# A change to a kernel

A Trainium2 kernel in raw Bass. Each change is traced through the code before it is run; then its result is given, and at the end why.

## The inputs

From the reference program:

~~~python
D_MODEL = 1024
BATCH = 1
SEQ = 512
DEPTH = 1
CHUNK = 64
N_MEM = 256
MIX_WIDTH = D_MODEL
M_WIDTH = MIX_WIDTH // 2
M_HEADS = 4
M_HDIM = M_WIDTH // M_HEADS
M_CONV = 4
F_BIAS_LO = 3.0
F_BIAS_HI = 6.0
R_WIDTH = MIX_WIDTH - M_WIDTH
R_HDIM = 64
R_HEADS = R_WIDTH // R_HDIM
R_DECAY_LORA = 64
R_AAA_LORA = 64
R_GATE_LORA = 160
DECAY_SCALE = math.exp(-0.5)
X_HEADS = 4
X_HDIM = D_MODEL // X_HEADS
D_FF = 2816
FFN_CONV = 3
NORM_EPS = 1e-6
GN_EPS = 64e-5
M_COLS = 4 * M_WIDTH + 2 * M_HEADS
R_COLS = 3 * R_WIDTH + R_DECAY_LORA + R_AAA_LORA + R_GATE_LORA
IN_COLS = M_COLS + R_COLS
MEM_LEN = 256
ROPE_THETA = 500000.0
EPS = 1e-6
NEG = -1e30
Q_BLOCK = 128
N_BRANCH = 3
BRANCH_WIDTH = 512
A_HEADS = 8
A_HEAD_DIM = 64
A_ROT = A_HEAD_DIM // 4
IDX_HEADS = 8
IDX_DIM = 64
IDX_ROT = IDX_DIM // 4
TOPK_MAX = 256
B_HEADS = 8
B_NOPE = 64
B_ROPE = 32
B_VDIM = 64
B_QK = B_NOPE + B_ROPE
B_Q_RANK = 384
B_KV_RANK = 256
M_HEAD_DIM = 128
_drawn_inputs = setup_inputs
def setup_inputs(seed=0):
    out = dict(first_inputs(seed))
    for name, value in second_inputs(seed + 1).items():
        if name != "x":
            out[name + "_2"] = value
    return out
def setup_inputs(seed=0):
    import zlib
    import numpy as np
    out = dict(_drawn_inputs(seed))
    spreads = {}
    factors = {'norm_mix': 2.811,
     'm_conv_b': 7.819,
     'm_norm_g': 6.73,
     'r_a0': 3.293,
     'r_kk': 8.0,
     'r_gn_g': 7.506,
     'r_gn_b': 6.72,
     'norm_x': 8.0,
     'norm_mem': 8.0,
     'norm_ffn': 3.866,
     'f_conv_b': 5.644,
     'norm_final': 2.756,
     'g_norm_2': 7.951,
     'g_qn_a_2': 8.0,
     'g_kn_a_2': 8.0,
     'g_cq_2': 8.0,
     'g_ckv_2': 8.0,
     'g_qn_b_2': 8.0,
     'g_kn_b_2': 8.0,
     'g_mem_2': 8.0,
     'g_qn_m_2': 8.0,
     'g_kn_m_2': 8.0}
    for name, (base, spread) in spreads.items():
        noise = np.random.default_rng([zlib.crc32(name.encode()), seed]).standard_normal(out[name].shape)
        drawn = base * np.exp(spread * noise) if base else spread * noise
        out[name] = __import__('jax').numpy.asarray(drawn.astype(out[name].dtype))
    for name, factor in factors.items():
        out[name] = (out[name] * factor).astype(out[name].dtype)
    return out
~~~

## The kernel

This version passes the check below. Parts that the changes do not touch are left out, as marked.

~~~python
import math
from contextlib import ExitStack, contextmanager
import numpy as np
import concourse.bass as bass
from concourse import mybir
F32 = mybir.dt.float32
F32R = mybir.dt.float32r
I32 = mybir.dt.int32
ALU = mybir.AluOpType
ACT = mybir.ActivationFunctionType
AX = mybir.AxisListType.X
P = 128
S = 512
D = 1024
DT = D // P
ST = S // P
MEM = 256
# ... lines 18 to 21 left out
MW, MH, MHD = 512, 4, 128
RW, RH, RHD = 512, 8, 64
CH = 64
NCH = S // CH
PAIRS = RW // P
# ... lines 27 to 43 left out
SLOT = 1024
# ... lines 45 to 49 left out
def padded(blocks, before=0):
# ... lines 51 to 54 left out
    def feats(name, mat, col, width, rows=D, step=P):
        for c in range(0, width, step):
            plan.append((name, feature_tile(mat, col + c, min(step, width - c), rows)))
    def toks(name, mat, col, rows=D, width=512):
# ... lines 59 to 114 left out
def vector_table(inputs):
    cols = []
    def put(name, vec, size=P, start=0):
        vec = np.asarray(vec).reshape(-1)
        VECTORS[name] = len(cols)
        for r in range(0, len(vec), size):
            c = np.zeros(P, np.float32)
            part = vec[r:r + size]
# ... lines 123 to 183 left out
class Counter:
    def __init__(self, sem):
        self.sem, self.base, self.total = sem, 0, 0
    def inc(self):
        self.total += 1
        return self.sem, 1
    def ge(self, n):
        return self.sem, self.base + n
    def all(self):
        return self.sem, self.base + self.total
class Kernel:
    def __init__(self, nc, ctx):
        self.nc, self.ctx, self.counters, self.names = nc, ctx, {}, 0
        self.small = 0
        self.dumped = False
# ... lines 199 to 203 left out
    def stage(self):
        with self.nc.Block() as block:
            yield block
        for s in self.counters.values():
            s.base += s.total
            s.total = 0
    def sbuf(self, ctx, name, shape, dt=F32):
        return ctx.enter_context(self.nc.sbuf_tensor(name, shape, dt))
    def fresh(self, name):
        self.names = self.names + 1
        return f"{name}_{self.names}"
    def const(self, name, rows=P):
        at, n = self.const_at[name]
        return self.consts[0:rows, at:at + n]
    def vec(self, name, tile=0, rows=P):
        c = VECTORS[name] + tile
        return self.vecs[0:rows, c:c + 1]
    def slot(self, t):
        return self.parts[:, t % PARTS, 0, :], self.parts[:, t % PARTS, 1, :]
    def prefetch(self, sp, used_at_end):
# ... lines 224 to 232 left out
    def split_high(self, act, upto):
        while self.split_h < min(len(self.plan), upto):
# ... lines 235 to 238 left out
            self.nc.scalar.copy(self.parts[:, t % PARTS, 0, 0:w], self.ring[:, t % SLOTS, 0:w]).then_inc(self.high_ready, 1)
            self.split_h += 1
    def split_low(self, pool, upto):
        while self.split_l < min(len(self.plan), upto):
            t, w = self.split_l, block_width(self.plan[self.split_l][1])
            pool.wait_ge(self.high_ready, t + 1)
            self.nc.gpsimd.tensor_tensor(self.parts[:, t % PARTS, 1, 0:w], self.ring[:, t % SLOTS, 0:w],
                                         self.parts[:, t % PARTS, 0, 0:w].bitcast(F32), ALU.subtract).then_inc(self.low_ready, 1)
            self.split_l += 1
    def prefetch_split(self, sp):
        self.split_at_end = max(self.split_at_end, self.split_l)
        self.prefetch(sp, self.used_before)
    def load_small(self, sp, dst, src):
        sp.dma_start(dst, src).then_inc(self.small_landed, 16)
        self.small += 16
    def small_load(self):
        return self.small_landed, self.small
    def tile_ready(self, t):
        return self.low_ready, t + 1
class Halves:
    def __init__(self, hi, lo):
        self.hi, self.lo = hi, lo
# ... lines 261 to 269 left out
class Chain:
    def __init__(self, eng, count):
        self.eng, self.count = eng, count
    def __call__(self, ins):
        ins.then_inc(*self.count.inc())
        self.eng.wait_ge(*self.count.all())
def feature_major(x, ktiles=DT, n=S):
    def emit(k, pe, t0, bank, arriving=None):
# ... lines 278 to 289 left out
class Job:
    def __init__(self, name, emit, engine, take, tiles=1):
        self.name, self.emit, self.engine, self.take, self.tiles = name, emit, engine, take, tiles
def project(k, jobs, arriving=None, before=None, after=None, banks=8):
# ... lines 294 to 300 left out
    with k.stage() as block:
        @block.sync
        def _(sp):
            if before:
                before(sp)
            k.prefetch(sp, k.used)
            if after:
                after(sp)
        @block.tensor
        def _(pe):
            if arriving:
                arriving.pe(pe)
            for i, (job, (t0, t1)) in enumerate(zip(jobs, slots)):
# ... lines 314 to 316 left out
                if i >= banks:
                    pe.wait_ge(*taken[jobs[i - banks].engine].ge(nth[i - banks]))
# ... lines 319 to 328 left out
        def _(act):
            if arriving:
                if slots[0][0]:
                    k.split_high(act, slots[0][0] + LEAD)
                arriving.act(act)
            take_out(act, "act")
        @block.vector
        def _(dve):
            if arriving:
                arriving.dve(dve)
            take_out(dve, "dve")
        @block.gpsimd
        def _(pool):
            if arriving:
                if slots[0][0]:
                    k.split_low(pool, slots[0][0] + LEAD)
                arriving.pool(pool)
            k.split_low(pool, k.used + LEAD)
class Background:
    def __init__(self, k, jobs):
        self.k, self.jobs, self.first = k, jobs, k.used
        self.pe_at = self.act_at = 0
        self.alone = len(jobs)
        self.taken = k.taken_in_background
        k.taken_in_background += len(jobs)
    def bank(self, i):
        return (i - self.alone) % 7 if i >= self.alone else 7
    def pe(self, pe, steps):
        k = self.k
        for at in range(self.pe_at, min(self.pe_at + steps, DT * len(self.jobs))):
            i, kt = divmod(at, DT)
            t = self.first + i
            if kt == 0:
                assert k.plan[t][0] == self.jobs[i][0]
                pe.wait_ge(*k.tile_ready(t))
                before = [j for j in range(i) if self.bank(j) == self.bank(i)]
                if before:
                    pe.wait_ge(k.background_taken, self.taken + before[-1] + 1)
# ... lines 367 to 373 left out
    def take(self, act, i):
        act.wait_ge(self.k.tile_used, self.first + i + 1)
        self.k.nc.scalar.copy(self.jobs[i][1], self.k.banks[self.bank(i)]).then_inc(self.k.background_taken, 1)
    def act(self, act, steps):
        for at in range(self.act_at, min(self.act_at + steps, DT * len(self.jobs))):
            i, kt = divmod(at, DT)
            if kt == 0:
                if i:
                    self.take(act, i - 1)
                self.k.split_high(act, self.first + i + 1 + LEAD)
            self.act_at = at + 1
# ... lines 385 to 389 left out
            def _(pe):
                self.pe(pe, rest)
            @block.scalar
            def _(act):
                self.act(act, rest)
                self.take(act, len(self.jobs) - 1)
            @block.gpsimd
            def _(pool):
                k.split_low(pool, k.split_h)
            @block.sync
            def _(sp):
                k.prefetch_split(sp)
# ... lines 402 to 404 left out
    def act(self, act, steps):
        pass
def project_tokens(k, name, x, tokens, take, ktiles=DT, width=512, before=None):
    nt = tokens // P
    first, per = k.used, SLOT // width
# ... lines 410 to 414 left out
        def _(sp):
            if before:
                before(sp)
            k.prefetch(sp, k.used)
# ... lines 419 to 431 left out
        def _(act):
            k.split_high(act, first + n + LEAD)
            act.wait_ge(k.tile_used, first + n)
            for t in range(nt):
                take(act, t, k.banks[t][:, 0:width])
        @block.gpsimd
        def _(pool):
            k.split_low(pool, k.used + LEAD)
class Norms:
    def __init__(self, k, ctx, groups, n=S, per=1, room=None, landed=None):
        nt = n // P
        self.landed = landed
        self.k, self.groups, self.n, self.per, self.nt = k, groups, n, per, nt
# ... lines 445 to 449 left out
        if room is None:
            room = k.sbuf(ctx, k.fresh("norm_room"), [P, 6, n])
# ... lines 452 to 458 left out
        for i, (g, first, last, src, dst, rows, gain) in enumerate(self.tiles):
# ... lines 460 to 465 left out
                uses += 1
    def ready(self, i):
        G = self.k.counter
        return G("norm_low").ge((i + 1) // 2) if i % 2 else G("low_dve").ge(i // 2 + 1)
# ... lines 470 to 476 stand in the diff
                square, use = self.squares[i][0:2]
                if use is not None and use >= self.R:
                    act.wait_ge(*G("added" if self.multi else "sums_ready").ge(use - self.R + 1))
# ... lines 480 to 485 stand in the diff
            rows = self.groups[g][1][0][2]
            act.wait_ge(*G("rstd_ready").ge(1))
            if g >= self.W:
                act.wait_ge(*G("turned_ready").ge(g - self.W + 1))
            for h in range(per):
                last = nc.scalar.copy(self.wide[:, g % self.W, :, h * RHD:(h + 1) * RHD] if per == 2 else self.wide[:, g % self.W, :, 0:rows],
                                      self.st[:, :, g * per + h:g * per + h + 1].to_broadcast([P, nt, RHD if per == 2 else rows]))
            last.then_inc(*G("wide_ready").inc())
        if self.split:
            for i, (g, first, last, src, dst, rows, gain) in enumerate(tiles):
                act.wait_ge(*G("whole_ready").ge(i + 1))
                nc.scalar.copy(dst.hi, self.whole[0:rows, i % self.N, :]).then_inc(*G("norm_high").inc())
    def pool(self, pool):
        k, nc, G, n, nt, per, tiles = self.k, self.k.nc, self.k.counter, self.n, self.nt, self.per, self.tiles
        for i, (g, first, last, src, dst, rows, gain) in enumerate(tiles):
# ... lines 501 to 513 left out
    def pe(self, pe):
        k, nc, G, n, nt, per, tiles = self.k, self.k.nc, self.k.counter, self.n, self.nt, self.per, self.tiles
# ... lines 516 to 519 left out
        for i, (g, first, last, src, dst, rows, gain) in enumerate(tiles):
# ... lines 521 to 533 left out
        for g in range(len(self.groups)):
            rows = self.groups[g][1][0][2]
            pe.wait_ge(*G("wide_ready").ge(g + 1))
            if g >= 3:
                pe.wait_ge(*G("normed").ge(g - 2))
            for j in range(nt):
                mm = nc.tensor.transpose(k.banks[4 + g % 3][0:rows, j * P:(j + 1) * P], self.wide[:, g % self.W, j, 0:rows],
                                         k.const("ident"))
            mm.then_inc(*G("turned_ready").inc())
    def dve(self, dve):
        k, nc, G, n, nt, per, tiles = self.k, self.k.nc, self.k.counter, self.n, self.nt, self.per, self.tiles
        if self.landed:
            dve.wait_ge(*self.landed(None))
        if self.multi:
            for i, (g, first, last, src, dst, rows, gain) in enumerate(tiles):
                if not first:
                    square, use, name, count = self.squares[i]
                    dve.wait_ge(*G(name).ge(count))
                    if tiles[i - 1][1]:
                        dve.wait_ge(*G("square_act").ge(self.squares[i - 1][3]))
                    elif use:
                        dve.wait_ge(*G("added").ge(use))
                    nc.vector.tensor_tensor(self.added[0:rows, g, :], self.added[0:rows, g, :], square,
                                            ALU.add).then_inc(*G("added").inc())
        dve.wait_ge(*G("sums_ready").ge(len(self.groups)))
        g0 = 0
        while g0 < len(self.groups):
            size, g1 = self.groups[g0][0], g0
            while g1 < len(self.groups) and self.groups[g1][0] == size:
                g1 += 1
            cols = slice(g0 * per, g1 * per)
            ins = nc.vector.tensor_scalar(self.st[:, :, cols], k.psum[:, 0:nt, cols], 1.0 / size, EPS, ALU.mult, ALU.add)
# ... lines 566 to 575 left out
        for g, (_, members) in enumerate(self.groups):
            dve.wait_ge(*G("turned_ready").ge(g + 1))
            for m, (src, dst, rows, gain) in enumerate(members):
                if self.split and i >= self.N:
                    dve.wait_ge(*self.ready(i - self.N))
                ins = nc.vector.scalar_tensor_tensor(out=self.whole[0:rows, i % self.N, :] if self.split else dst, in0=src, scalar=gain[0:rows],
                                                     in1=k.banks[4 + g % 3][0:rows, 0:n], op0=ALU.mult, op1=ALU.mult)
                ins.then_inc(*(G("whole_ready") if self.split else G("normed")).inc())
                if self.split and i % 2 == 1:
                    low(i - 1)
# ... lines 586 to 616 stand in the diff
                                  ALU.mult, ALU.add))
    for j in range(taps - 2, -1, -1):
        lag = taps - 1 - j
        ins = nc.vector.scalar_tensor_tensor(out=dst[:, lag:S], in0=bank[:, 0:S - lag], scalar=k.vec(f"{weights}{j}", tile),
                                             in1=dst[:, lag:S], op0=ALU.mult, op1=ALU.add)
# ... lines 622 to 624 left out
class Gating:
    def __init__(self, k, y, z, sg, dst, tiles):
        self.k, self.y, self.z, self.sg, self.dst, self.tiles = k, y, z, sg, dst, tiles
# ... lines 628 to 635 left out
    def act(self, act):
        G = self.k.counter
        for t in range(self.tiles):
            self.k.nc.scalar.activation(self.z[:, t, :], self.z[:, t, :], ACT.Silu).then_inc(*G("silu_ready").inc())
        for t in range(self.tiles):
            act.wait_ge(*G("gated_ready").ge(t + 1))
            self.k.nc.scalar.copy(self.dst.hi[:, t, :], self.z[:, t, :]).then_inc(*G("high_made").inc())
        for m in range(DT):
            self.k.nc.scalar.activation(self.sg[:, m, :], self.sg[:, m, :], ACT.Sigmoid).then_inc(*G("gate_ready").inc())
# ... lines 645 to 653 left out
class Splitting:
    def __init__(self, k, src, dst, tiles):
        self.k, self.src, self.dst, self.tiles = k, src, dst, tiles
# ... lines 657 to 662 left out
    def act(self, act):
        for t in range(self.tiles):
            self.k.nc.scalar.copy(self.dst.hi[:, t, :], self.src[:, t, :]).then_inc(*self.k.counter("high_made").inc())
    def dve(self, dve):
        for t in range(self.tiles):
            dve.wait_ge(*self.k.counter("high_made").ge(t + 1))
            self.k.nc.vector.tensor_tensor(self.dst.lo[:, t, :], self.src[:, t, :], self.dst.hi[:, t, :].bitcast(F32),
                                           ALU.subtract).then_inc(*self.k.counter("low_made").inc())
    def pool(self, pool):
        pass
def mixer(k):
    nc = k.nc
    with ExitStack() as ctx:
        k.y = k.sbuf(ctx, "y", [P, DT, S])
        with ExitStack() as in_ctx:
# ... lines 678 to 684 left out
            with ExitStack() as m_ctx:
                qk = k.sbuf(m_ctx, "qk", [P, 2 * MH, S])
# ... lines 687 to 700 left out
def mixer_inputs(k, h, normed, lora, qk, v, o, ipre, fpre, rkv, wd, ad, gd):
# ... lines 702 to 709 left out
        def _(sp):
            sp.wait_ge(*k.tables_landed)
        @block.vector
        def _(dve):
            c = VECTORS["mu_rkv"]
            nc.vector.tensor_scalar(k.keep_share[:], k.vecs[:, c:c + 16], -1.0, 1.0, ALU.mult, ALU.add)
# ... lines 716 to 720 left out
    jobs = [Job("m_o", feature_major(h), "act",
# ... lines 722 to 731 left out
def mlstm(k, qk, v, o, ipre, fpre, wd, gd, first):
    nc = k.nc
    y = k.y
    with ExitStack() as ctx:
# ... lines 736 to 738 left out
        top = k.sbuf(ctx, "gate_top", [MH, S])
        low = k.sbuf(ctx, "gate_floor", [MH, S])
        u_col = k.sbuf(ctx, "u_col", [P, ST, MH])
        abs_ready, ln_ready, rows_ready = k.counter("abs_ready"), k.counter("ln_ready"), k.counter("rows_ready")
        floor_ready = k.counter("floor_ready")
        with k.stage() as block:
            @block.scalar
            def _(act):
# ... lines 747 to 749 left out
                act.wait_ge(*abs_ready.ge(1))
# ... lines 751 to 759 left out
            def _(dve):
                chain = Chain(dve, k.counter("dve_step"))
                nc.vector.scalar_tensor_tensor(out=tmp[:], in0=fpre[:], scalar=-1.0, in1=fpre[:],
                                               op0=ALU.mult, op1=ALU.max).then_inc(*abs_ready.inc())
# ... lines 764 to 771 left out
                nc.vector.tensor_tensor(low[:], top[:], run[:], ALU.add).then_inc(*rows_ready.inc())
# ... lines 773 to 795 left out
        G = k.counter
# ... lines 797 to 819 left out
        def norm_sums(pe, h, step):
            if step == 1:
# ... lines 822 to 824 left out
                nc.tensor.matmul(k.banks[7], k.const("ones"), hm[:, h % 2, :], start=True, stop=True).then_inc(*meaned.inc())
            if step == 2:
                pe.wait_ge(*G("square_ready").ge(h + 1))
                nc.tensor.matmul(k.banks[7], k.const("ones"), sq[:, h % 2, :], start=True, stop=True).then_inc(*meaned.inc())
        def norm_functions(act, h, step):
            if step == 0:
# ... lines 831 to 833 left out
                nc.scalar.copy(hm[:, h % 2, :], k.banks[3 + 2 * (h % 2)]).then_inc(*G("hidden_ready").inc())
                nc.scalar.activation(rs[:, h % 2, :], k.banks[4 + 2 * (h % 2)], ACT.Square,
                                     scale=math.sqrt(EPS)).then_inc(*G("den_ready").inc())
# ... lines 837 to 842 left out
        def norm_values(dve, chain, h, step):
            hb, rb = hm[:, h % 2, :], rs[:, h % 2, :]
            if step == 1:
                dve.wait_ge(*meaned.ge(2 * h + 1))
                nc.vector.scalar_tensor_tensor(out=hb, in0=k.banks[7], scalar=-1.0 / MHD, in1=hb,
                                               op0=ALU.mult, op1=ALU.add).then_inc(*G("centred_ready").inc())
            if step == 2:
# ... lines 850 to 852 left out
                nc.vector.scalar_tensor_tensor(out=rb, in0=k.banks[7], scalar=1.0 / MHD, in1=rb,
                                               op0=ALU.mult, op1=ALU.add).then_inc(*G("var_ready").inc())
# ... lines 855 to 860 left out
        with k.stage() as block:
            @block.tensor
            def _(pe):
                for h in range(MH):
# ... lines 865 to 870 left out
                    for j in range(ST):
# ... lines 872 to 876 left out
                        nc.tensor.matmul(k.banks[1 + n % 2][:, 0:width[j]], qk[:, MH + h, j * P:(j + 1) * P],
                                         qk[:, h, j * P:S], start=True, stop=True).then_inc(*sent.inc())
# ... lines 879 to 924 left out
def shifted(k, dve, chain, bank, dst, mu, tile, rows=P, at=0):
# ... lines 926 to 932 left out
def rwkv(k, rkv, wd, ad, gd, lora, first):
    nc, G, y = k.nc, k.counter, k.y
    with ExitStack() as ctx:
        step_T = k.sbuf(ctx, "step_T", [P, PAIRS, NCH, CH])
        gain = k.sbuf(ctx, "gain", [P, PAIRS, NCH, CH])
# ... lines 938 to 953 left out
class Operands:
    def __init__(self, k, p, rkv, wd, ad, lora, decay, values):
        self.k, self.p, self.wd, self.ad, self.lora, self.decay = k, p, wd, ad, lora, decay
        self.alpha, self.rho, self.beta, self.kappa = (values[:, i, :] for i in range(4))
        self.c, self.a, self.t1, self.t2 = (k.x[:, 4 + i, :] for i in range(4))
        self.r, self.kr, self.v = rkv[:, p, :], rkv[:, PAIRS + p, :], rkv[:, 2 * PAIRS + p, :]
    def pe(self, pe, step):
        k, nc, G, lora = self.k, self.k.nc, self.k.counter, self.lora
# ... lines 962 to 975 left out
        k, nc, G, p = self.k, self.k.nc, self.k.counter, self.p
# ... lines 977 to 991 left out
        k, nc, G, p = self.k, self.k.nc, self.k.counter, self.p
        chain = Chain(dve, G("dve_step"))
# ... lines 994 to 1024 left out
    nc, G = k.nc, k.counter
# ... lines 1026 to 1028 left out
    bank = [b.rearrange("p (u t) -> p u t", u=ST) for b in k.banks]
# ... lines 1030 to 1050 left out
        def _(act):
            for i in range(4):
                act.wait_ge(*G("turned_ready").ge(i + 1))
                nc.scalar.copy(turned[:, i, :, :], bank[i]).then_inc(*G("turned_taken").inc())
# ... lines 1055 to 1126 left out
        def _(dve):
            for i, b in enumerate(levels):
                for e in range(2):
                    dve.wait_ge(*G("xcx_ready").ge(2 * i + e + 1))
                    nc.vector.tensor_tensor(inv[:, e], inv[:, e], bank[3 * e + 1], ALU.subtract)
                    nc.vector.tensor_tensor(invT[:, e], invT[:, e], bank[3 * e + 2], ALU.subtract).then_inc(*G("inverse_ready").inc())
                if following and i != 1:
                    following.dve(dve, (0, 2, 3, 4).index(i))
# ... lines 1135 to 1159 left out
        def _(act):
            for e in range(2):
                act.wait_ge(*G("wu_ready").ge(e + 1))
                nc.scalar.mul(wu[:, e], bank[e], -1.0).then_inc(*G("wu_taken").inc())
            act.wait_ge(*G("parts_ready").ge(1))
            nc.scalar.copy(k.y[:, 4 + p, :], k.banks[3])
        @block.vector
        def _(dve):
            dve.wait_ge(*G("parts_ready").ge(1))
            nc.vector.tensor_tensor(query[:, p, :], k.banks[2], rho, ALU.add)
            for q in range(2):
                step, new = (k.banks[b + 2 * q][:, 0:ST * CH].rearrange("p (c k) -> p c k", c=ST) for b in (4, 5))
                for e in range(2):
                    nc.vector.tensor_tensor(step_T[half[e], p, q::2], step[half[e]], over_units(ident[half[e], half[e]]), ALU.add)
                nc.vector.tensor_tensor(gain[:, p, q::2], new, decay[:, p, q::2].unsqueeze(2).to_broadcast([P, ST, CH]), ALU.mult)
def rwkv_recurrence(k, state, step_T, gain, query, decay):
    nc, G = k.nc, k.counter
    half = [slice(0, CH), slice(CH, P)]
    bank = [b[:, 0:PAIRS * CH].rearrange("p (q v) -> p q v", q=PAIRS) for b in k.banks]
    with k.stage() as block:
        @block.sync
        def _(sp):
            sp.dma_start(k.x[:], k.xT).then_inc(k.small_landed, 16)
            k.small += 16
            sp.wait_ge(k.small_landed, k.small)
# ... lines 1185 to 1213 left out
def rwkv_finish(k, rkv, gd, lora, scratch):
    nc, G = k.nc, k.counter
    t = [scratch[:, i, :] for i in range(PAIRS)]
    y = [k.y[:, 4 + p, :] for p in range(PAIRS)]
    with k.stage() as block:
        @block.tensor
        def _(pe):
            for p in range(PAIRS):
                nc.tensor.matmul(k.banks[p], k.const("ones_half"), y[p], start=True, stop=True).then_inc(*G("sums_ready").inc())
            for p in range(PAIRS):
# ... lines 1224 to 1228 left out
                nc.tensor.matmul(k.banks[p], k.const("ones_half"), t[p], start=True, stop=True).then_inc(*G("sums_ready").inc())
        @block.scalar
        def _(act):
            for p in range(PAIRS):
                act.wait_ge(*G("centred_ready").ge(p + 1))
                nc.scalar.activation(t[p], y[p], ACT.Square).then_inc(*G("square_ready").inc())
            for p in range(PAIRS):
                act.wait_ge(*G("var_ready").ge(p + 1))
                nc.scalar.activation(t[p], t[p], ACT.Sqrt).then_inc(*G("root_ready").inc())
        @block.vector
        def _(dve):
            chain = Chain(dve, G("dve_step"))
            for p in range(PAIRS):
                dve.wait_ge(*G("sums_ready").ge(p + 1))
                nc.vector.scalar_tensor_tensor(out=y[p], in0=k.banks[p], scalar=-1.0 / RHD, in1=y[p], op0=ALU.mult,
                                               op1=ALU.add).then_inc(*G("centred_ready").inc())
            for i in range(PAIRS + 1):
                if i < PAIRS:
                    dve.wait_ge(*G("sums_ready").ge(PAIRS + i + 1))
                    nc.vector.tensor_scalar(t[i], k.banks[i], 1.0 / RHD, GN_EPS, ALU.mult, ALU.add).then_inc(*G("var_ready").inc())
# ... lines 1249 to 1262 left out
class Unit:
    def __init__(self, pairs, keys, value, width, out, row=0, mask=None):
        self.pairs, self.keys, self.value, self.width, self.out, self.row, self.mask = (
            pairs, keys, value, width, out, row, mask)
def attend(k, units, scale, background=Idle(), pace=0):
    nc, G = k.nc, k.counter
# ... lines 1269 to 1271 left out
    NS, NB = 4, 3
    with ExitStack() as ctx:
        s = k.sbuf(ctx, k.fresh("scores"), [P, NS, S])
        pT = k.sbuf(ctx, k.fresh("probT"), [P, 2, S])
        small = k.sbuf(ctx, k.fresh("row_stats"), [P, NS, 4])
        with k.stage() as block:
# ... lines 1278 to 1335 left out
            def _(act):
                for i in range(n + 3):
                    if i < n:
# ... lines 1339 to 1343 left out
                        nc.scalar.activation(s[:, i % NS, 0:un.keys], src, ACT.Exp, bias=small[:, i % NS, 1:2],
                                             scale=1.0 if un.mask is not None else scale,
                                             accum_out=small[:, i % NS, 2:3]).then_inc(*expd.inc())
                        background.act(act, pace)
                    if 0 <= i - 2 < n:
# ... lines 1349 to 1352 left out
                        nc.scalar.copy(pT[:, m % 2, 0:un.keys], k.banks[3 + m % 2][:, 0:un.keys]).then_inc(*copied.inc())
# ... lines 1354 to 1361 left out
            def _(pool):
                k.split_low(pool, k.split_h)
            @block.sync
            def _(sp):
                k.prefetch_split(sp)
def memory_attention(k):
    nc = k.nc
    with ExitStack() as ctx:
# ... lines 1370 to 1373 left out
        raw = k.sbuf(ctx, "memory", [P, DT, MEM])
# ... lines 1375 to 1397 left out
    return mem, rms_norm(k, ctx, raw, mem, gain, MEM, landed=lambda i: k.small_load())
# ... lines 1399 to 1407 left out
def glu(k, h, arriving, gate, act_t):
# ... lines 1409 to 1418 left out
    def high(act, f):
        act.wait_ge(*value_taken.ge(f + 1))
        nc.scalar.copy(act_t.hi[:, f, :], gate[:, f % GATES, :]).then_inc(*high_made.inc())
# ... lines 1422 to 1425 left out
    with k.stage() as block:
        @block.sync
        def _(sp):
            k.prefetch(sp, k.used)
        @block.tensor
        def _(pe):
            arriving.pe(pe)
            for f in range(FT):
                for half, taken in enumerate((conv_ready, value_taken)):
                    t = first + 2 * f + half
                    if f >= 4:
                        pe.wait_ge(*taken.ge(f - 3))
                    feature_major(h)(k, pe, t, k.banks[2 * (f % 4) + half], None if f or half else arriving)
# ... lines 1439 to 1463 left out
        def _(pool):
            arriving.pool(pool)
            for f in range(FT):
                k.split_low(pool, first + 2 * f + 2 + LEAD)
# ... lines 1468 to 1519 stand in the diff
        tmp = k.sbuf(ctx, k.fresh("turned_half"), [P, 2, S])
        with k.stage() as block:
            @block.tensor
            def _(pe):
                for i, (x, rows, matrix, cos, sin) in enumerate(items):
                    if i >= 2:
                        pe.wait_ge(*G("sin_taken").ge(i - 1))
                    nc.tensor.matmul(k.banks[i % 2][0:rows, :], matrix, x, start=True, stop=True).then_inc(*G("swapped").inc())
                    background.pe(pe, 1)
# ... lines 1529 to 1538 left out
            def _(act):
                background.act(act, len(items))
            @block.gpsimd
            def _(pool):
                k.split_low(pool, k.split_h)
            @block.sync
            def _(sp):
                k.prefetch_split(sp)
def choose_keys(k, qi, ki, wi, chosen, background):
    nc, G = k.nc, k.counter
    with ExitStack() as ctx:
        r = k.sbuf(ctx, "relu_dots", [P, 4, S])
        top = k.sbuf(ctx, "top8", [P, ST, 8])
        with k.stage() as block:
# ... lines 1553 to 1577 left out
            def _(dve):
# ... lines 1579 to 1582 left out
                for t in range(1, ST):
# ... lines 1584 to 1597 left out
                    nc.vector.tensor_tensor(acc, acc, k.const("causal")[:, S - keys:S], ALU.add).then_inc(*chosen_step[t].inc())
# ... lines 1599 to 1612 left out
            def _(pool):
                k.split_low(pool, k.split_h)
            @block.sync
            def _(sp):
                k.prefetch_split(sp)
def gates(k, name, z, sg):
    return Background(k, [(name, z[:, t, :]) for t in range(BW // P)] + [("gate", sg[:, m, :]) for m in range(DT)])
def close_branch(k, n, y, z, sg, merged, before=None):
# ... lines 1621 to 1633 left out
def sparse_branch(k, merged):
    nc = k.nc
    with ExitStack() as ctx:
        y, z, sg = k.sbuf(ctx, "a_y", [P, 4, S]), k.sbuf(ctx, "a_z", [P, 4, S]), k.sbuf(ctx, "a_gate", [P, DT, S])
        with ExitStack() as at_ctx:
            qk = k.x
            v = k.sbuf(at_ctx, "a_v", [P, ST, AH * AHD])
            chosen = k.sbuf(at_ctx, "a_chosen", [P, ST, S])
            with ExitStack() as index_ctx:
                qi = k.sbuf(index_ctx, "a_qi", [P, 4, S])
                ki = k.sbuf(index_ctx, "a_ki", [P, S])
# ... lines 1645 to 1654 stand in the diff
                        nc.scalar.copy(ki[half * AHD:(half + 1) * AHD, :], bank[0:AHD, :])
# ... lines 1656 to 1662 stand in the diff
                    def _(pe):
                        for t in range(ST):
                            last = nc.tensor.matmul(k.banks[0][:, t * AH:(t + 1) * AH], wiT[:, t * P:(t + 1) * P],
                                                    k.const("ident", AH)[:, 0:AH], start=True, stop=True)
                        last.then_inc(*k.counter("turned_ready").inc())
                    @block.vector
                    def _(dve):
                        dve.wait_ge(*k.counter("turned_ready").ge(1))
                        nc.vector.tensor_copy(wi[:].rearrange("p t h -> p (t h)"), k.banks[0][:, 0:ST * AH])
                background = gates(k, "a_z", z, sg)
                head_norms(k, [(qk[:, t, :], P, 2, AHD, "g_qn_a_2" if t < 4 else "g_kn_a_2") for t in range(8)],
                           room=sg)
# ... lines 1675 to 1690 left out
def latent_branch(k, merged):
    nc = k.nc
    with ExitStack() as ctx:
        y, z, sg = k.sbuf(ctx, "b_y", [P, 4, S]), k.sbuf(ctx, "b_z", [P, 4, S]), k.sbuf(ctx, "b_gate", [P, DT, S])
        with ExitStack() as at_ctx:
# ... lines 1696 to 1699 left out
            with ExitStack() as c_ctx:
                ch = halves(k, c_ctx, "b_c", [P, 5, S])
                c = q
                jobs = [Job("b_c", feature_major(k.h), "act", lambda e, cc, b, t=t: nc.scalar.copy(c[:, t, :], b)) for t in range(5)]
# ... lines 1704 to 1711 left out
                with k.stage() as block:
                    @block.sync
                    def _(sp):
                        k.prefetch(sp, k.used)
# ... lines 1716 to 1726 left out
                    def _(act):
                        k.split_high(act, t + 1 + LEAD)
                        act.wait_ge(k.tile_used, t + 1)
                        for h in range(BH):
                            nc.scalar.copy(key[0:BNOPE, h, :], k.banks[h // 2][BNOPE * (h % 2):BNOPE * (h % 2) + BNOPE, :])
                    @block.gpsimd
                    def _(pool):
                        k.split_low(pool, k.used + LEAD)
                    @block.vector
                    def _(dve):
                        for h in range(BH):
                            nc.vector.tensor_copy(key[rope, h, :], k.rope_key)
# ... lines 1739 to 1749 stand in the diff
            for h in range(BH):
                rows = slice(BV * (h % 2), BV * (h % 2) + BV)
                for t in range(ST):
                    keys, tok = (t + 1) * P, slice(t * P, (t + 1) * P)
                    units.append(Unit([(q[0:BQK, h, tok], key[0:BQK, h, 0:keys])], keys,
                                      [(0, lambda c, h=h: v[:, c, h * BV:(h + 1) * BV])], BV,
                                      y[rows, h // 2, tok], BV * (h % 2), k.const("causal")[:, S - keys:S]))
# ... lines 1757 to 1760 left out
        close_branch(k, 1, y, z, sg, merged, before=lambda sp: k.load_small(sp, k.memory_rows, k.mem2T))
def memory_branch(k, merged):
    nc = k.nc
    with ExitStack() as ctx:
        y, z, sg = k.sbuf(ctx, "m2_y", [P, 4, S]), k.sbuf(ctx, "m2_z", [P, 4, S]), k.sbuf(ctx, "m2_gate", [P, DT, S])
        with ExitStack() as at_ctx:
# ... lines 1767 to 1769 left out
            with ExitStack() as mem_ctx:
# ... lines 1771 to 1773 left out
                project_tokens(k, "m2_v", mem, MEM, lambda act, t, b: nc.scalar.copy(value[:, t, :], b),
                               before=lambda sp: sp.dma_start(k.x[:], k.x_spill).then_inc(k.spilled, 16))
# ... lines 1776 to 1789 left out
def second_block(k):
    nc = k.nc
    with ExitStack() as ctx:
        merged = k.sbuf(ctx, "merged", [P, DT, S])
# ... lines 1794 to 1807 left out
        with k.stage() as block:
            @block.sync
            def _(sp):
                sp.wait_ge(k.spilled, 32)
        add_to_x(k, "w_out_2", mh, arriving=Splitting(k, merged, mh, DT), after=store)
def build(nc, weights, vectors, constants, xT, memT, mem2T, lora, positions, out, plan, const_at, n_vec, stop=None):
    with ExitStack() as ctx:
        k = Kernel(nc, ctx)
        k.plan, k.weights, k.const_at, k.loaded, k.used, k.stop, k.out = plan, weights, const_at, 0, 0, stop, out
# ... lines 1817 to 1824 left out
        k.landed = [ctx.enter_context(nc.semaphore(f"slot{i}_landed")) for i in range(SLOTS)]
        k.high_ready = ctx.enter_context(nc.semaphore("high_ready"))
        k.low_ready = ctx.enter_context(nc.semaphore("low_ready"))
        k.spilled = ctx.enter_context(nc.semaphore("spilled"))
        k.x_spill = nc.dram_tensor("x_spill", (P, DT, S), F32, kind="Internal").ap()
        k.xT, k.split_h, k.split_l, k.used_before, k.split_at_end = xT, 0, 0, 0, 0
# ... lines 1831 to 1834 left out
        k.small_landed = ctx.enter_context(nc.semaphore("small_landed"))
        k.stored = ctx.enter_context(nc.semaphore("out_stored"))
        k.lora, k.memT, k.mem2T, k.positions = lora, memT, mem2T, positions
        def load_inputs(sp):
            for half, sem in enumerate(x_landed):
                part = slice(half * DT // 2, (half + 1) * DT // 2)
                sp.dma_start(k.x[:, part, :], xT[:, part, :]).then_inc(sem, 16)
# ... lines 1842 to 1849 left out
def dump(k, name, ap):
# ... lines 1851 to 1853 left out
            def _(sp):
                n = ap.shape[0]
                sp.dma_start(k.out.rearrange("p t n -> p (t n)")[0:n, 0:ap.free_size()], ap).then_inc(k.stored, 16)
                sp.wait_ge(k.stored, 16)
        k.dumped = True
        return True
def stages(k):
    mixer(k)
    if k.dumped: return
    if dump(k, "x1", k.x[:]): return
    memory_attention(k)
# ... lines 1865 to 1872 stand in the diff
    from concourse.bass_utils import run_bass_kernel_spmd as _run
    plan = weight_plan()
    weights = np.zeros((len(plan), P, SLOT), np.float32)
    mats = {n: np.asarray(inputs[n][0]) for n in ("w_in", "w_out", "x_wq", "x_wkv", "x_wo", "f_up", "f_down",
                                      "w_in_2", "w_uq_2", "w_ukv_2", "w_mem_kv_2", "w_branch_2", "w_out_2")}
    mats["w_branch_2"] = mats["w_branch_2"].reshape(-1, D)
    for t, (_, blocks) in enumerate(plan):
        at = 0
        for mat, row, rows, col, cols in blocks:
# ... lines 1882 to 1903 left out
~~~

## The check

Each version is built for the chip and then run in the instruction-level simulator with its race detector on. The run must end, and the outputs must be finite and agree with the reference within bounds. A version can fail by a data race, a semaphore race, a deadlock, NaN or inf, wrong values, a read of memory that it has not written, or a refusal by the build. The simulator fills memory that was never written with NaN and refuses most reads of bytes that still belong to an earlier tile.

## Change 1, to the kernel above

~~~diff
--- before.py
+++ after.py
@@ -470,7 +470,7 @@
     def all_ready(self, pe):
         for i in range(max(0, len(self.tiles) - 2), len(self.tiles)):
             pe.wait_ge(*self.ready(i))
-    def act(self, act):
+    def act(self, act, beside=None):
         k, nc, G, n, nt, per, tiles = self.k, self.k.nc, self.k.counter, self.n, self.nt, self.per, self.tiles
         for i, (g, first, last, src, dst, rows, gain) in enumerate(tiles):
             if not self.by_pool[i]:
@@ -480,6 +480,8 @@
                 if self.landed:
                     act.wait_ge(*self.landed(i))
                 nc.scalar.activation(square, src, ACT.Square).then_inc(*G("square_act").inc())
+        if beside:
+            beside.act(act)
         act.wait_ge(*G("mean_ready").ge(1))
         nc.scalar.activation(self.st[:], self.st[:], ACT.Sqrt).then_inc(*G("root_ready").inc())
         for g in range(len(self.groups)):
@@ -586,31 +588,34 @@
                 i += 1
         if self.split and i % 2:
             low(i - 1)
-def norm_stage(k, groups, n=S, per=1, room=None):
+def norm_stage(k, groups, n=S, per=1, room=None, beside=None):
     with ExitStack() as ctx:
         norms = Norms(k, ctx, groups, n, per, room)
         with k.stage() as block:
+            @block.sync
+            def _(sp):
+                if beside:
+                    beside.sp(sp)
+                k.prefetch(sp, k.used)
             @block.scalar
             def _(act):
-                norms.act(act)
+                norms.act(act, beside)
             @block.gpsimd
             def _(pool):
                 norms.pool(pool)
-                k.split_low(pool, k.split_h)
             @block.tensor
             def _(pe):
                 norms.pe(pe)
             @block.vector
             def _(dve):
+                if beside:
+                    beside.dve(dve)
                 norms.dve(dve)
-            @block.sync
-            def _(sp):
-                k.prefetch_split(sp)
 def rms_norm(k, ctx, src, dst, gain, n=S, tiles=DT, room=None, landed=None):
     return Norms(k, ctx, [(tiles * P, [(src[:, t, 0:n], dst[:, t, 0:n], P, k.vec(gain, t)) for t in range(tiles)])], n,
                  room=room, landed=landed)
-def head_norms(k, items, n=S, room=None):
-    norm_stage(k, [(size, [(x, x, rows, k.vec(gain))]) for x, rows, per, size, gain in items], n, items[0][2], room)
+def head_norms(k, items, n=S, room=None, beside=None):
+    norm_stage(k, [(size, [(x, x, rows, k.vec(gain))]) for x, rows, per, size, gain in items], n, items[0][2], room, beside)
 def conv(k, dve, chain, bank, dst, weights, bias, tile, taps):
     nc = k.nc
     chain(nc.vector.tensor_scalar(dst, bank, k.vec(f"{weights}{taps - 1}", tile), k.vec(bias, tile),
@@ -1468,52 +1473,40 @@
                 if f:
                     low(pool, f - 1)
             low(pool, FT - 1)
-def rope_tables(k, freq, cos, sin, spill=False):
-    nc, G = k.nc, k.counter
-    tables = [(freq, cos, sin)]
-    magic = 1.5 * 2.0 ** 23
-    c1 = 6.28125
-    c2 = float(np.float32(2 * math.pi - c1))
-    c2 = float((np.array([c2], np.float32).view(np.uint32) & 0xFFFFF000).view(np.float32)[0])
-    c3 = 2 * math.pi - c1 - c2
-    top = float(np.nextafter(np.float32(math.pi), np.float32(0)))
-    with ExitStack() as ctx:
-        raw = k.sbuf(ctx, k.fresh("pos_raw"), [P, S], I32)
-        pos = k.sbuf(ctx, k.fresh("pos"), [P, S])
-        turns = k.sbuf(ctx, k.fresh("pos_turns"), [P, S])
-        with k.stage() as block:
-            @block.sync
-            def _(sp):
-                sp.dma_start(raw[:], k.positions.to_broadcast([P, S])).then_inc(k.small_landed, 16)
-                k.small += 16
-                if spill:
-                    sp.dma_start(k.x_spill, k.x[:]).then_inc(k.spilled, 16)
-                    sp.wait_ge(k.spilled, 16)
-            @block.vector
-            def _(dve):
-                chain = Chain(dve, G("dve_step"))
-                dve.wait_ge(k.small_landed, k.small)
-                chain(nc.vector.tensor_copy(pos[:], raw[:]))
-                for i, (freq, cos, sin) in enumerate(tables):
-                    chain(nc.vector.tensor_scalar(cos, pos[:], k.const(freq), None, ALU.mult))
-                    chain(nc.vector.tensor_scalar(turns[:], cos, 1.0 / (2 * math.pi), magic, ALU.mult, ALU.add))
-                    chain(nc.vector.tensor_scalar(turns[:], turns[:], -magic, None, ALU.add))
-                    for part in (c1, c2, c3):
-                        chain(nc.vector.scalar_tensor_tensor(out=cos, in0=turns[:], scalar=-part, in1=cos,
-                                                             op0=ALU.mult, op1=ALU.add))
-                    nc.vector.tensor_scalar(cos, cos, top, -top, ALU.min, ALU.max).then_inc(*G("angle_ready").inc())
-                for i, (freq, cos, sin) in enumerate(tables):
-                    dve.wait_ge(*G("abs_ready").ge(i + 1))
-                    nc.vector.tensor_scalar(cos, cos, -1.0, math.pi / 2, ALU.mult, ALU.add).then_inc(*G("cos_arg_ready").inc())
-            @block.scalar
-            def _(act):
-                for i, (freq, cos, sin) in enumerate(tables):
-                    act.wait_ge(*G("angle_ready").ge(i + 1))
-                    nc.scalar.activation(sin, cos, ACT.Sin)
-                    nc.scalar.activation(cos, cos, ACT.Abs).then_inc(*G("abs_ready").inc())
-                for i, (freq, cos, sin) in enumerate(tables):
-                    act.wait_ge(*G("cos_arg_ready").ge(i + 1))
-                    nc.scalar.activation(cos, cos, ACT.Sin)
+class RopeTables:
+    def __init__(self, k, ctx, freq, cos, sin, room):
+        self.k, self.freq, self.cos, self.sin = k, freq, cos, sin
+        self.raw = k.sbuf(ctx, k.fresh("pos_raw"), [P, S], I32)
+        self.pos, self.turns = room[:, 0, :], room[:, 1, :]
+    def sp(self, sp):
+        self.k.load_small(sp, self.raw[:], self.k.positions.to_broadcast([P, S]))
+    def dve(self, dve):
+        k, nc, G, cos = self.k, self.k.nc, self.k.counter, self.cos
+        pos, turns = self.pos, self.turns
+        magic = 1.5 * 2.0 ** 23
+        c1 = 6.28125
+        c2 = float(np.float32(2 * math.pi - c1))
+        c2 = float((np.array([c2], np.float32).view(np.uint32) & 0xFFFFF000).view(np.float32)[0])
+        c3 = 2 * math.pi - c1 - c2
+        top = float(np.nextafter(np.float32(math.pi), np.float32(0)))
+        chain = Chain(dve, G("dve_step"))
+        dve.wait_ge(*k.small_load())
+        chain(nc.vector.tensor_copy(pos, self.raw[:]))
+        chain(nc.vector.tensor_scalar(cos, pos, k.const(self.freq), None, ALU.mult))
+        chain(nc.vector.tensor_scalar(turns, cos, 1.0 / (2 * math.pi), magic, ALU.mult, ALU.add))
+        chain(nc.vector.tensor_scalar(turns, turns, -magic, None, ALU.add))
+        for part in (c1, c2, c3):
+            chain(nc.vector.scalar_tensor_tensor(out=cos, in0=turns, scalar=-part, in1=cos, op0=ALU.mult, op1=ALU.add))
+        nc.vector.tensor_scalar(cos, cos, top, -top, ALU.min, ALU.max).then_inc(*G("angle_ready").inc())
+        dve.wait_ge(*G("abs_ready").ge(1))
+        nc.vector.tensor_scalar(cos, cos, -1.0, math.pi / 2, ALU.mult, ALU.add).then_inc(*G("cos_arg_ready").inc())
+    def act(self, act):
+        k, nc, G = self.k, self.k.nc, self.k.counter
+        act.wait_ge(*G("angle_ready").ge(1))
+        nc.scalar.activation(self.sin, self.cos, ACT.Sin)
+        nc.scalar.activation(self.cos, self.cos, ACT.Abs).then_inc(*G("abs_ready").inc())
+        act.wait_ge(*G("cos_arg_ready").ge(1))
+        nc.scalar.activation(self.cos, self.cos, ACT.Sin)
 def rotate_tiles(k, items, background):
     nc, G = k.nc, k.counter
     with ExitStack() as ctx:
@@ -1645,10 +1638,15 @@
                 wi = k.sbuf(index_ctx, "a_wi", [P, ST, AH])
                 wiT = k.sbuf(index_ctx, "a_wiT", [AH, S])
                 cos, sin = k.sbuf(index_ctx, "cos_a", [P, S]), k.sbuf(index_ctx, "sin_a", [P, S])
-                rope_tables(k, "freq_a", cos[:], sin[:], spill=True)
+                norm_stage(k, [(D, [(k.x[:, t, :], k.x[:, t, :], P, k.vec("norm_final", t)) for t in range(DT)])],
+                           room=merged, beside=RopeTables(k, index_ctx, "freq_a", cos[:], sin[:], sg))
+                if dump(k, "x4", k.x[:]): return
                 if dump(k, "rope", cos[:]): return
                 copy = lambda dst: (lambda e, c, b: nc.scalar.copy(dst, b[0:dst.shape[0], :]))
-                jobs = [Job("a_qk", feature_major(k.h), "act", copy(qk[:, t, :])) for t in range(8)]
+                def first_copy(act, chain, bank):
+                    act.wait_ge(k.spilled, 16)
+                    return nc.scalar.copy(qk[:, 0, :], bank)
+                jobs = [Job("a_qk", feature_major(k.h), "act", copy(qk[:, t, :]) if t else first_copy) for t in range(8)]
                 jobs += [Job("a_qi", feature_major(k.h), "act", copy(qi[:, t, :])) for t in range(4)]
                 def small(act, chain, bank):
                     for half in range(2):
@@ -1656,7 +1654,8 @@
                     nc.scalar.copy(wiT[:], bank[AHD:AHD + AH, :])
                     return nc.scalar.copy(k.rope_key, bank[P - BROPE:P, :])
                 jobs.append(Job("a_small", feature_major(k.h), "act", small))
-                project(k, jobs, rms_norm(k, index_ctx, k.x, k.h, "g_norm_2", room=sg))
+                project(k, jobs, rms_norm(k, index_ctx, k.x, k.h, "g_norm_2", room=sg),
+                        before=lambda sp: sp.dma_start(k.x_spill, k.x[:]).then_inc(k.spilled, 16))
                 project_tokens(k, "a_v", k.h, S, lambda act, t, b: nc.scalar.copy(v[:, t, :], b))
                 with k.stage() as block:
                     @block.tensor
@@ -1739,11 +1738,10 @@
                 project_tokens(k, "b_uv", ch[:, 3:5, :], S, lambda act, t, b: nc.scalar.copy(v[:, t, :], b), ktiles=2)
             with ExitStack() as rope_ctx:
                 cos, sin = k.sbuf(rope_ctx, "cos_b", [P, S]), k.sbuf(rope_ctx, "sin_b", [P, S])
-                rope_tables(k, "freq_b", cos[:], sin[:])
                 background = gates(k, "b_z", z, sg)
                 head_norms(k, [(q[0:BQK, h, :], BQK, 1, BQK, "g_qn_b_2") for h in range(BH)] +
                            [(key[0:BQK, h, :], BQK, 1, BQK, "g_kn_b_2") for h in range(BH)],
-                           room=sg)
+                           room=sg, beside=RopeTables(k, rope_ctx, "freq_b", cos[:], sin[:], z))
                 rotate_tiles(k, [(x[0:BQK, h, :], BQK, k.const("rotate_b", BQK), cos[0:BQK], sin[0:BQK])
                                  for x in (q, key) for h in range(BH)], background)
             units = []
@@ -1865,8 +1863,6 @@
     if dump(k, "x2", k.x[:]): return
     conv_glu(k)
     if dump(k, "x3", k.x[:]): return
-    norm_stage(k, [(D, [(k.x[:, t, :], k.x[:, t, :], P, k.vec("norm_final", t)) for t in range(DT)])])
-    if dump(k, "x4", k.x[:]): return
     second_block(k)
 def kernel(stop=None, **inputs):
     import concourse.bacc as _bacc
~~~

### Trace

1. Hunks in order.
 - `Norms.act`: gains `beside`, emitted after the squares and before the wait on `mean_ready`.
 - `norm_stage`: SP block moves first, calls `beside.sp` and `k.prefetch(sp, k.used)`; Pool loses `k.split_low(pool, k.split_h)`; DVE emits `beside.dve` before `norms.dve`.
 - `head_norms`: passes `beside`.
 - `rope_tables` becomes `RopeTables`; `pos` and `turns` move to `room[:, 0, :]` and `room[:, 1, :]`; `raw` stays its own int32 tile.
 - `sparse_branch`: the final norm runs here, `room=merged`, tables in `sg`; the spill moves to the `project` stage; `first_copy` waits for `spilled` 16.
 - `latent_branch`: tables run beside the head norms, with `z` as scratch.
 - `stages`: the old norm stage is removed.

2. New operands. `pos` and `turns` are `[128, 512]` fp32 views of `sg` (8 tiles) or `z` (4 tiles), so indices 0 and 1 are in bounds. `pos` is written by `tensor_copy(pos, self.raw[:])` before the multiply reads it; `turns` is written before its first read. `raw` is filled by `load_small`, and SP is built first, so `dve.wait_ge(*k.small_load())` captures the count including this load's 16. The wait is for the full total, which is what the Trainium skill's DMA page asks before data may be taken as landed.

3. Overlap of scratch. In the sparse stage the norm's room is `merged` and the tables use `sg`: distinct buffers. `sg` is handed to `rms_norm` only in the next `project`, after the stage has ended. In the latent stage the room is `sg` and the tables use `z`; the gates that write `z` are emitted by `rotate_tiles(..., background)`, a later stage. No overlap there.

4. Spill. Is `k.x` overwritten by `qk` tile 0 before the spill has read it? `before` issues the DMA incrementing `spilled` by 16, and `first_copy` waits `spilled` 16 on ScalarE before its copy; tiles 1 to 7 follow on that same queue. Norm reads of `k.x` by DVE precede h, which the projections need. The increment comes from a DMA that waits for nothing on this path, so this closes. The final wait for 32 in `second_block` still has the spill and the reload as its two increments.

5. Prefetch and splitting. Could the new `k.prefetch(sp, k.used)` wait for a tile whose split has been removed? `Background.__init__` is printed whole and leaves `k.used` alone, so the call `gates(...)` before `head_norms` does not advance it. The preceding `project_tokens` ends with `k.split_low(pool, k.used + LEAD)`. Lines 224 to 232 of `prefetch` are left out, so the exact slot condition cannot be read; the arguments match those used by `project`. Nothing printed shows a fault.

6. Queue order between the table and the norm. ScalarE now runs: all its squares, then `beside.act` (wait `angle_ready` 1, Sin, Abs incrementing `abs_ready`, wait `cos_arg_ready` 1, Sin), then the wait on `mean_ready`. DVE runs: the whole of `beside.dve`, including `dve.wait_ge(*G("abs_ready").ge(1))`, then `norms.dve`. So DVE reaches its first norm instruction only after ScalarE has issued every one of its squares and Abs. Can ScalarE finish its squares without DVE's norm work?

7. Head-norm case (latent). Each group has one member, so the recycling wait is
 `act.wait_ge(*G("added" if self.multi else "sums_ready").ge(use - self.R + 1))`
 on `sums_ready`, which `norms.dve` consumes rather than makes: `dve.wait_ge(*G("sums_ready").ge(len(self.groups)))`. PE makes the sums from squares. ScalarE drains its squares without DVE, then meets `angle_ready`, which DVE increments before waiting for `abs_ready`. No cycle on the printed lines.

8. Final-norm case (sparse). The list has one group with `DT` = 8 members over D = 1024, the multi form. The recycling wait is then on `added`, incremented only by
 `nc.vector.tensor_tensor(self.added[0:rows, g, :], ... ALU.add).then_inc(*G("added").inc())`
 in `norms.dve`. Tile 0 is `first` and takes no recycled slot; tiles 1 to 7 take uses 0 to 6, consistent with `elif use: dve.wait_ge(*G("added").ge(use))`.

9. Slot count. When no room is passed, the default room is `[P, 6, n]`. If `added` (one tile for one group) lies in that room, at most five remain for squares, fewer once `wide` takes its own. The lines that set R and `by_pool` (in 445 to 449 and 452 to 458) are left out, so R is bounded only on the reading that the squares live in that room.

10. Hand run with R = 5, the most generous such case, and alternate tiles on Pool: ScalarE squares tiles 0, 2, 4 and 6, whose uses are none, 1, 3 and 5. At tile 6, use 5 >= 5 gives a wait for `added` 1. With R = 2, tile 4 (use 3) already waits for `added` 2. `added` stands at its base at that moment, because DVE is at `abs_ready` 1 inside `beside.dve`. `abs_ready` is incremented by Abs, behind the stalled square on ScalarE. DVE waits for ScalarE and ScalarE for DVE.

11. Could Pool or PE break it? Neither increments `added`; PE's sums need the finished accumulation. A recycling wait on Pool alone would be harmless, since ScalarE would go on to `beside.act`. The cycle needs one ScalarE square with use >= R. The printed act loop carries the multi branch of that wait, which indicates that such a case exists. Before the change, the same wait was fed at once, since `norms.dve` was the first thing on DVE, and the tables ran in their own stage.

12. Remaining places. `cos` is passed through Sin and Abs in order on ScalarE, and the DVE rewrite waits for `abs_ready`, while the last Sin waits for `cos_arg_ready`. `Chain` waits on `dve_step` totals counted in the order DVE issues, so they stay consistent. `raw` adds 2 KiB that stays live through `index_ctx`; the total cannot be formed from the printed lines.

13. Weighing. Scratch, spill and load waits close. The circular wait in the sparse stage's final norm, `added` against `abs_ready`, depends on omitted values of R and `by_pool`, but the multi branch of the wait in the printed act loop makes recycling on ScalarE likely; it would then occur on every schedule. Forecast: a deadlock in that stage. If R covers every ScalarE square, the riskiest access is the `k.x` overwrite, closed by `act.wait_ge(k.spilled, 16)`.

Verdict before the run: it deadlocks (chance of passing: 27 in 100).

### Result

The version deadlocked.

~~~text
DeadlockException: Deadlock detected!
simulate(): machine quiescent with 39 timeline(s) still parked — deadlock:
  core 0 I-9308: parked on SemWait { wait: SyncWait { sync_type: semaphore, id: 116, ant_name: Some("added"), wait_mode: sem_ge_imm, wait_value: Some(30), wait_reg: None }, receive_overhead_ns: 8 }
  core 0 I-9324: parked on SemWait { wait: SyncWait { sync_type: semaphore, id: 116, ant_name: Some("added"), wait_mode: sem_ge_imm, wait_value: Some(29), wait_reg: None }, receive_overhead_ns: 35 }
  core 0 I-9328: parked on SemWait { wait: SyncWait { sync_type: semaphore, id: 116, ant_name: Some("added"), wait_mode: sem_ge_imm, wait_value: Some(35), wait_reg: None }, receive_overhead_ns: 29 }
[cut]
~~~

## Trying a fix

Steps 8 and 10 found this fault: `beside.dve` precedes every `added` increment. Four earlier eight-tile norms likely leave a base of 28, so 30, 29 and 35 mean 2, 1 and 7. Likely R = 4: uses 5 and 4 wait for 2 and 1; PE likely waits for 7.

~~~diff
--- before.py
+++ after.py
@@ -543,5 +543,5 @@
                                          k.const("ident"))
             mm.then_inc(*G("turned_ready").inc())
-    def dve(self, dve):
+    def dve(self, dve, beside=None):
         k, nc, G, n, nt, per, tiles = self.k, self.k.nc, self.k.counter, self.n, self.nt, self.per, self.tiles
         if self.landed:
@@ -558,4 +558,6 @@
                     nc.vector.tensor_tensor(self.added[0:rows, g, :], self.added[0:rows, g, :], square,
                                             ALU.add).then_inc(*G("added").inc())
+        if beside:
+            beside.dve(dve)
         dve.wait_ge(*G("sums_ready").ge(len(self.groups)))
         g0 = 0
@@ -609,7 +611,5 @@
             @block.vector
             def _(dve):
-                if beside:
-                    beside.dve(dve)
-                norms.dve(dve)
+                norms.dve(dve, beside)
 def rms_norm(k, ctx, src, dst, gain, n=S, tiles=DT, room=None, landed=None):
     return Norms(k, ctx, [(tiles * P, [(src[:, t, 0:n], dst[:, t, 0:n], P, k.vec(gain, t)) for t in range(tiles)])], n,
~~~

DVE now makes all seven additions before the table code, so squares and sums can finish; ScalarE then meets `angle_ready` as DVE reaches it, and both pass to the norm. Head norms have no additions and keep their order. No counter or space total changes. The remaining risk is a fault behind the deadlock, chiefly in the left-out `prefetch` condition with `k.used`; the moved spill has its waits. A pass is likely. Chance of passing: 85 in 100.

The patched version passed the check.

The pass bears out that the additions for which ScalarE's squares wait must not stand behind DVE's wait on `abs_ready`. The patch puts all seven ahead of it, and the run does not show how many ScalarE needs; it settles neither R nor the base of 28, and the patched version was not run on a chip. The patch cures the fault. It gives up only the table arithmetic ahead of the additions; the printed lines show no other place to mend.

## Why change 1 failed

The deciding rule comes from the code: a wait placed in one in-order stream must not precede the increments that the other stream needs to reach its answer. Before the change the tables had a stage of their own, so their waits stood before none of the norm's additions. A chip would likely hang too, since the Trainium skill's PSUM page calls the ScalarE and VectorE queues strict FIFO; not run.

The trace in hindsight. The forecast was right, by the real cause. Step 10 decided it, with step 8 supplying the stage's only source of `added`. Steps 9 to 11 rested on left-out lines for R and `by_pool`; the runs bear out the circular wait but do not print either value. Step 10's R = 5 and R = 2 were trial values, and its alternate tiles a guess. Step 6 holds: its order of DVE behind ScalarE's squares and Abs is the one that the patched version undoes.

To carry over. When work with cross-engine waits is inserted into two in-order streams, check on each stream that nothing the other needs before its increment stands behind the new wait, slot-recycling waits included.
